# A change to a kernel

A Trainium2 kernel in raw Bass. Each change is traced through the code before it is run; then its result is given, and at the end why.

## The inputs

From the reference program:

~~~python
D_MODEL = 1024
BATCH = 1
SEQ = 256
DEPTH = 1
HEAD_DIM = 64
D_MIX = D_MODEL
GDN_HEADS = (D_MIX // 2) // HEAD_DIM
GDN_WIDTH = GDN_HEADS * HEAD_DIM
SWA_Q_HEADS = (D_MIX - GDN_WIDTH) // HEAD_DIM
SWA_KV_HEADS = 2
SWA_GROUP = SWA_Q_HEADS // SWA_KV_HEADS
SWA_WIDTH = SWA_Q_HEADS * HEAD_DIM
SWA_KV_WIDTH = SWA_KV_HEADS * HEAD_DIM
WINDOW = 128
CONV_WIDTH = 4
CHUNK = 64
D_FF = ((8 * D_MODEL // 3 + 255) // 256) * 256
PROJ_WIDTH = 4 * GDN_WIDTH + 2 * GDN_HEADS + SWA_WIDTH + 2 * SWA_KV_WIDTH
EPS = 1e-6
DEPTH_2 = 2
N_MIXERS = 2
N_HEADS = 16
HEAD_DIM_2 = D_MODEL // N_HEADS
CONV_WIDTH_2 = 3
BRANCHES = ((128, 1), (512, 4), (2048, 16))
NUM_BUCKETS = 32
MAX_DISTANCE = 2048
D_FF_2 = ((8 * D_MODEL // 3 + 255) // 256) * 256
NEG_INF = -1e30
_drawn_inputs = setup_inputs
def setup_inputs(seed=0):
    out = dict(first_inputs(seed))
    for name, value in second_inputs(seed + 1).items():
        if name != "x":
            out[name + "_2"] = value
    return out
def setup_inputs(seed=0):
    import zlib
    import numpy as np
    out = dict(_drawn_inputs(seed))
    spreads = {}
    factors = {'q_norm_w': 3.393, 'k_norm_w': 3.835, 'rel_bias_2': 3.025, 'sinks': 6.881}
    for name, (base, spread) in spreads.items():
        noise = np.random.default_rng([zlib.crc32(name.encode()), seed]).standard_normal(out[name].shape)
        drawn = base * np.exp(spread * noise) if base else spread * noise
        out[name] = __import__('jax').numpy.asarray(drawn.astype(out[name].dtype))
    for name, factor in factors.items():
        out[name] = (out[name] * factor).astype(out[name].dtype)
    return out
~~~

## The kernel

This version passes the check below. Parts that the changes do not touch are left out, as marked.

~~~python
from contextlib import ExitStack
import numpy as np
import concourse.bass as bass
from concourse import mybir
F32, F32R = mybir.dt.float32, mybir.dt.float32r
ALU, ACT, AX = mybir.AluOpType, mybir.ActivationFunctionType, mybir.AxisListType
P = 128
T = 256
TT = T // P
D = 1024
KD = D // P
FF = 2816
# ... lines 13 to 15 left out
BIG = 1e30
BLOCK = 2048
# ... lines 18 to 24 stand in the diff
CONV_BASE, CONV_OUT = 48, 60
QKV_BASE, ATT_OUT = 97, 109
N_WEIGHTS = 146
MOD_START = (0, 8, 16, 20, 24)
MOD_COLS = (0, 2048, 4096, 5120)
MOD_TOTAL = MOD_START[-1]
LOOP_W = 14
MOD_AT = ((0, 8), (LOOP_W, 12)) + tuple((FFN_BASE[0] + 3 * j + 2, 1) for j in (2, 3, 4, 5))
def raw_index(w):
    return w + sum(n for at, n in MOD_AT if at <= w)
STREAM_ORDER = [(raw_index(w), "w", w) for w in range(N_WEIGHTS)]
# ... lines 36 to 43 stand in the diff
    return FFN_BASE[f] + 3 * j + (4 if j < JF - 1 else 2)
def steps_of_pe():
    at, n = {}, 0
    for w in range(FFN_BASE[0]):
        n += 1
        at[w] = n
# ... lines 50 to 69 left out
    at = {w: w % 3 for w in range(FFN_BASE[0])}
# ... lines 71 to 78 left out
SLOT = slots()
# ... lines 80 to 84 left out
    out, at = {}, 0
# ... lines 86 to 89 left out
C_AT, N_CONST = columns(CONSTS)
N_FIRST = C_AT["ones"][1]
# ... lines 92 to 95 left out
BIG_INDEX = {n: i for i, (n, _) in enumerate(BIG_LIST)}
def big_reads(upto, engine):
# ... lines 98 to 104 stand in the diff
        self.gab_loaded = new("gab_loaded")
        self.t5_loaded = new("t5_loaded")
        self.t5_stored = new("t5_stored")
        self.tables_loaded = new("tables_loaded")
        self.out_stored = new("out_stored")
        self.pool_zeroed = new("pool_zeroed")
        self.c_act = new("c_act")
        self.mod_accumulated = new("mod_accumulated")
        self.mod_summed = new("mod_summed")
        self.mod_ready = new("mod_ready")
        self.dve_step = new("dve_step")
        self.act_step = new("act_step")
        self.hi_ready = new("hi_ready")
        self.lo_ready = new("lo_ready")
        self.block_used = new("block_used")
# ... lines 120 to 139 left out
        self.rstd_ready = new("rstd_ready")
        self.t_ready = new("t_ready")
        self.h_hi_ready = new("h_hi_ready")
        self.h_lo_ready = new("h_lo_ready")
# ... lines 144 to 222 left out
        self.t5_row = new("t5_row")
def build(nc, stream, x_in, consts_in, vectors_in, gab_in, t5_onehot, t5_log, rel_bias, out):
# ... lines 225 to 230 stand in the diff
        raw = sb("raw", [P, RING, BLOCK])
        w_hi = sb("w_hi", [P, RING, BLOCK], F32R)
        w_lo = sb("w_lo", [P, RING, BLOCK], F32R)
        x = sb("x_res", [P, KD, T])
        nt = sb("norm_tmp", [P, KD, T])
        h_hi = sb("h_hi", [P, KD, T], F32R)
        h_lo = sb("h_lo", [P, KD, T], F32R)
# ... lines 238 to 244 stand in the diff
        qk_w = sb("qk_w", [P, 1])
        root_tmp = sb("root_tmp", [P, 1])
        piece_sums = sb("piece_sums", [P, TT, 2])
        rrow = sb("rms_row", [P, T])
        rrow2 = sb("rms_row_squared", [P, T])
# ... lines 250 to 257 left out
        def vecs(name):
            a, b = V_AT[name]
            return vec[:, a:b]
        ident, tri, future, headsel, ones = (const(n) for n in ("ident", "tri", "future", "headsel", "ones"))
        level_mask = [consts[:, C_AT["levels"][0] + P * i:C_AT["levels"][0] + P * (i + 1)] for i in range(NEXP + 1)]
        with ExitStack() as one:
            def p1(name, shape, dt=F32):
                return sb(name, shape, dt, one)
            kqb = p1("keys_queries", [P, 12, T])
# ... lines 267 to 270 left out
            AT, X, qkT, XT = (p1(n, [P, 4, 4 * P]) for n in ("AT", "X_inv", "qkT", "XT"))
            inv_b = p1("inv_b", [P, 4 * 4 * P])
            inv_p = p1("inv_p", [P, 4 * 4 * P])
            qs = p1("qs", [P, 4, T])
            ks = p1("ks", [P, T])
# ... lines 276 to 279 left out
            gab_wl = p1("gab_wl", [P, KD * 16], F32R)
            gt = p1("gate_tmp", [P, 8, TT * 8])
            beta, g, Gs, coefk, coefq = (p1(n, [P, TT * 8]) for n in ("beta", "g", "Gs", "coefk", "coefq"))
            kds = p1("kds", [P, 2, 8])
            hs = p1("head_stat", [P, 3, TT * 16])
# ... lines 285 to 298 stand in the diff
        vT = inv_p[:, 0:1024].rearrange("p (a b) -> p a b", a=4)
        pad = inv_p[:, 1024:1024 + 2 * 259].rearrange("p (a b) -> p a b", a=2)
        cacc = XT[:, 0, :]
        u0, vn, r1 = inv_b[:, 0:512], inv_b[:, 512:1024], inv_b[:, 1024:1536]
        S1 = inv_b[:, 1536:1792]
# ... lines 304 to 325 left out
        mod_accs[3] = flat(sc2[:, :, :])[:, 0:BLOCK // 2]
        acc = ctx.enter_context(nc.psum_tensor("acc", [P, 2048], F32))
        A = [acc[:, 512 * i:512 * (i + 1)] for i in range(4)]
        B = [ctx.enter_context(nc.psum_tensor(f"bank{i}", [P, 512], F32)) for i in range(4, 8)]
        STAT = B[2]
# ... lines 331 to 336 left out
        HALF = P // 2
        def first_halves(ap, l):
            return ap.rearrange("p (n two c) -> p n two c", two=2, c=1 << l)[:, :, 0, :]
# ... lines 340 to 346 stand in the diff
        def low_of(w):
            return w_lo[:, SLOT[w], :] if SLOT[w] < 3 else w_lo2[:, SLOT[w] - 3, :]
        def gate_and_up(w, tiles):
            pair = tiles[SLOT[w] // 3][:, 0:2, :]
            return pair.rearrange("p two (k c) -> p two k c", k=KD)
# ... lines 352 to 354 left out
            return o_hi[:, 2 * (j % 2):2 * (j % 2) + 2, :], o_lo[:, 2 * (j % 2):2 * (j % 2) + 2, :]
# ... lines 356 to 368 stand in the diff
                else:
                    sp.wait_ge(s.staged_dve, 1)
                sp.dma_start(out[:, 4 * c:4 * c + 4, P * t:P * t + P],
                             stage[:, 4 * c:4 * c + 4, P * t:P * t + P]).then_inc(s.out_stored, 16)
# ... lines 373 to 378 stand in the diff
            pool.dma_start(t5_scratch.ap(), t5r[:, :]).then_inc(s.t5_stored, 16)
            four = lambda b: b.rearrange("p (i c) -> p i c", i=4)
            pool.wait_ge(s.masks_loaded, 16)
            pool.wait_ge(s.head_rms, 1)
            for gi in range(4):
                rk = hs[:, 2, 16 * (gi // 2):16 * (gi // 2) + 8].rearrange("p (i two) -> p i two", two=2)[:, :, gi % 2]
# ... lines 385 to 390 stand in the diff
                                   ALU.mult).then_inc(s.x_masked, 1)
# ... lines 392 to 405 stand in the diff
            pool.memset(cu[:, :, 0:2], 0.0).then_inc(s.pool_zeroed, 1)
            pool.wait_ge(s.tables_loaded, 32)
        @block.scalar
        def _(act):
            steps = [0]
            def link(ins):
                steps[0] += 1
# ... lines 413 to 426 stand in the diff
                act.activation(high_of(w), raw[:, r % RING, :], ACT.Copy).then_inc(s.hi_ready, 1)
            def squares(n):
                link(act.activation(root_tmp[:, :], ones, ACT.Sqrt))
# ... lines 430 to 435 stand in the diff
                act.activation(rms[:, :], inv[:, :], ACT.Sqrt).then_inc(s.rms_ready, 1)
# ... lines 437 to 461 stand in the diff
                act.activation(dest[w], cacc.rearrange("p (a b) -> p a b", a=2), ACT.Silu).then_inc(s.feature_ready, 1)
# ... lines 463 to 465 left out
            for w in range(6):
# ... lines 467 to 473 stand in the diff
                if w:
                    feature(w - 1)
                if w == 0:
                    act.wait_ge(s.gab_product, 1)
                    act.activation(gabT, B[0][0:16, 0:T], ACT.Copy).then_inc(s.gab_copied, 1)
                if w == 2:
# ... lines 480 to 482 left out
                    act.activation(gt[:, 4, 0:8], vecs("a_log"), ACT.Exp).then_inc(s.gate_exp, 1)
                    act.wait_ge(s.gate_dve, 2)
                    act.activation(gt[:, 5, :], gt[:, 7, :], ACT.Ln).then_inc(s.gate_exp, 1)
            two = lambda b: b.rearrange("p (a b) -> p a b", a=2)
            hi(8)
            feature(5)
            act.wait_ge(s.block_used, 7)
            act.activation(zT[:, 0:2, :], two(A[2]), ACT.Silu).then_inc(s.proj_evac, 1)
# ... lines 491 to 493 left out
            act.wait_ge(s.block_used, 8)
            act.activation(zT[:, 2:4, :], two(A[3]), ACT.Silu).then_inc(s.proj_evac, 1)
            act.wait_ge(s.decay_dve, 1)
            act.activation(kds[:, 1, :], kds[:, 0, :], ACT.Exp).then_inc(s.decay_act, 1)
            for w in (8, 9):
                hi(w + 2)
                act.wait_ge(s.block_used, w + 1)
                act.activation(qs[:, 2 * (w - 8):2 * (w - 8) + 2, :], two(A[w % 4]), ACT.Copy).then_inc(s.proj_evac, 1)
# ... lines 502 to 506 left out
            act.wait_ge(s.block_used, 11)
            act.activation(ks[:, :], A[2][:, 0:256], ACT.Copy).then_inc(s.proj_evac, 1)
            act.activation(swa_vT, A[2][:, 256:512], ACT.Copy).then_inc(s.proj_evac, 1)
# ... lines 510 to 518 left out
            def exps(a, sc):
                act.wait_ge(s.negmax_ready, a + 1)
                for hh in range(4):
                    for part, (c0, c1) in enumerate(((0, 256), (256, 384))):
                        act.activation(sc[:, hh, c0:c1], sc[:, hh, c0:c1], ACT.Exp,
                                       bias=soft[:, 1, 2 * hh + part:2 * hh + part + 1],
# ... lines 525 to 584 left out
            def silu(f, j, t):
# ... lines 586 to 588 left out
                act.activation(sg[:, T * t:T * t + T], B[t][:, 0:256], ACT.Silu,
                               scale=rms[:, t:t + 1] if f else 1.0).then_inc(s.silu_ready, 1)
# ... lines 591 to 660 left out
            for i in range(5):
# ... lines 662 to 668 left out
                if i < 4:
                    hi(w + 5)
                    hi(w + 6)
                    act.wait_ge(s.block_used, STEP[w + 2])
                    for t in range(TT):
                        act.activation(v2[:, i % 2, t, :], A[2][:, 256 * t:256 * t + 256], ACT.Copy, scale=rms[:, t:t + 1]).then_inc(s.v_scaled, 1)
# ... lines 675 to 687 left out
            for i, (c, t) in enumerate(BY_TOKENS[0:3]):
                act.wait_ge(s.y_turned, i + 1)
                act.activation(stage[:, 4 * c:4 * c + 4, P * t:P * t + P], Bs[(2, 3, 0)[i]].rearrange("p (k c) -> p k c", k=4),
                               ACT.Copy).then_inc(s.staged_act, 1)
        @block.vector
        def _(dve):
            steps = [0]
            def link(ins):
                steps[0] += 1
# ... lines 697 to 756 stand in the diff
                        low(k - 1)
                low(KD - 1)
            def residual(last):
                for m in range(KD):
                    if m < KD - 2:
                        dve.wait_ge(s.acc_tile_done, m // 2 + 1)
                    else:
                        dve.wait_ge(s.block_used, last + 1)
                    dve.scalar_tensor_tensor(out=x[:, m, :], in0=acc[:, 256 * m:256 * m + 256], scalar=gate1[:, m:m + 1], in1=x[:, m, :],
                                             op0=ALU.mult, op1=ALU.add).then_inc(s.x_ready, 1)
            dve.wait_ge(s.vectors_loaded, 16)
            dve.wait_ge(s.c_act, 1)
# ... lines 769 to 786 stand in the diff
                    dve.wait_ge(s.cum_ready, 1)
                    link(dve.tensor_copy(Gs[:, :], STAT[:, 32:48]))
                    dve.tensor_tensor(kds[:, 0, :], STAT[:, 48:56], Gs[:, 0:8], ALU.subtract).then_inc(s.decay_dve, 1)
                lo(w + 2)
                if w < 6:
# ... lines 792 to 795 left out
                    for mt in range(2):
                        o = cacc[:, 256 * mt:256 * mt + 256]
                        cw = V_AT["conv_w"][0] + 4 * (tile0 + mt)
                        dve.tensor_scalar(o, pad[:, mt, 0:256], vec[:, cw:cw + 1], None, ALU.mult).then_inc(s.dve_step, 1)
# ... lines 800 to 843 left out
            two = lambda b: b[:, :].rearrange("p (a b) -> p a b", a=2)
# ... lines 845 to 1005 left out
            def add_piece(r, i, c, t, last):
# ... lines 1007 to 1011 left out
                bank = acc_of[r][2 * c + t]
# ... lines 1013 to 1018 left out
                else:
                    dve.tensor_tensor(piece, bank, piece, ALU.add).then_inc(s.xt_done, 1)
            def turn(n, last):
                def low(k):
                    dve.wait_ge(s.h_hi_ready, 8 * n + 2 * (k // 2) + 2)
                    dve.scalar_tensor_tensor(out=h_lo[:, k, :], in0=turned(n, k), scalar=norm_scale[n][:, k:k + 1],
                                             in1=h_hi[:, k, :], op0=ALU.mult, op1=ALU.subtract).then_inc(s.h_lo_ready, 1)
# ... lines 1026 to 1046 left out
            def hid_low(f, j):
                high, low = hid_parts(j)
                dve.wait_ge(s.hid_hi_ready, JF * f + j + 1)
                dve.tensor_tensor(low.rearrange("p a b -> p (a b)"), B[2][:, :], high.rearrange("p a b -> p (a b)"),
                                  ALU.subtract).then_inc(s.hid_lo_ready, 1)
            def ffn(f, following):
                if f:
# ... lines 1054 to 1060 stand in the diff
                    if f == 0 and j in (2, 3, 4, 5):
                        accumulate(MOD_START[3] + j - 2)
                    lo(gate_block(f, j + 1) if j < JF - 1 else down_block(f, j))
# ... lines 1064 to 1071 left out
                    if f == 0 and j == 7:
                        modulation(3)
                    if j:
                        hid_low(f, j)
                if following:
# ... lines 1077 to 1083 stand in the diff
                    lo(w + 2)
                    lo(w + 3)
                    dve.wait_ge(s.row_copied, 1)
                    link(dve.tensor_tensor(rrow2[:, :], rrow[:, :], rrow[:, :], ALU.mult))
                lo(w + 4)
                dve.wait_ge(s.block_used, STEP[w + 1])
                link(dve.tensor_tensor(two(c_sb), two(conv_banks[i % 2][1]), both(rrow2[:, :]), ALU.mult))
                lo(w + 5)
                dve.wait_ge(s.block_used, STEP[w + 2])
                cu_in = cu[:, :, 2:T + 2]
                dve.tensor_tensor(cu_in, two(c_sb), two(conv_banks[i % 2][2]), ALU.mult).then_inc(s.cu_ready, 1)
# ... lines 1095 to 1109 left out
                dve.tensor_tensor(o_lo[:, 2 * i:2 * i + 2, :], yb, o_hi[:, 2 * i:2 * i + 2, :], ALU.subtract).then_inc(s.by_lo, 1)
# ... lines 1111 to 1117 left out
            for i in range(5):
# ... lines 1119 to 1135 left out
                if i < 4:
                    dve.wait_ge(s.block_used, STEP[w + 1])
                    dve.tensor_tensor(k2[:, i % 2, :, :], two(A[1]), both(rrow[:, :]), ALU.mult).then_inc(s.qk_scaled, 1)
# ... lines 1139 to 1167 left out
        def _(pe):
            def mm(o, l, r, start, stop):
                return pe.matmul(o, l, r, start=start, stop=stop, skip_group_check=True)
            def three(o, wh, wl, xh, xl, first, last):
# ... lines 1172 to 1177 stand in the diff
                wl = low_of(w).rearrange("p (k c) -> p k c", k=KD)
                order = [(k, mt) for k in range(KD) for mt in range(2)] if n is not None else \
                    [(k, mt) for mt in range(2) for k in range(KD)]
                for k, mt in order:
                    if n is not None and mt == 0:
                        if k == 2 and after_two is not None:
                            after_two()
                        pe.wait_ge(s.h_lo_ready, 8 * n + k + 1)
                    if halfway is not None and mt == 1 and k == 0:
                        halfway()
                    c = slice(P * mt, P * mt + P)
                    ins = three(bank[:, 256 * mt:256 * mt + 256], wh[:, k, c], wl[:, k, c], h_hi[:, k, :], h_lo[:, k, :],
                                k == 0 and mt == 0, k == KD - 1)
                ins.then_inc(s.block_used, 1)
            def row_block(w, oh_, ol_, k0, first=False, n=None, tiles=range(KD)):
                pe.wait_ge(s.lo_ready, w + 1)
                wh = high_of(w).rearrange("p (k c) -> p k c", k=2)
                wl = low_of(w).rearrange("p (k c) -> p k c", k=2)
# ... lines 1196 to 1204 left out
                if tiles[-1] == KD - 1:
                    ins.then_inc(s.block_used, 1)
            def token_rows(w, oh_, ol_, k0, banks, order=BY_FEATURES, first=False, r=None, halfway=None, before_last=None):
                pe.wait_ge(s.lo_ready, w + 1)
                wh = high_of(w).rearrange("p (k c) -> p k c", k=2)
                wl = low_of(w).rearrange("p (k c) -> p k c", k=2)
# ... lines 1211 to 1223 left out
                ins.then_inc(s.block_used, 1)
            def turn(n, half):
                pe.wait_ge(s.xt_done, 4 * (n - 2) + 2 * half + 2)
# ... lines 1227 to 1240 left out
            def rstd(n):
                pe.wait_ge(s.rms_ready, n + 1)
# ... lines 1243 to 1265 stand in the diff
                        o = STAT[:, col + t * width + 2 * i:col + t * width + 2 * i + 2]
                        ins = mm(o, src(i, t), headsel, True, True)
                return ins
            def wait_bank(w):
                v = w - 4
                if 0 <= v < 6:
                    pe.wait_ge(s.pad_ready, v + 1)
                elif v >= 6:
# ... lines 1274 to 1280 stand in the diff
                    pe.wait_ge(s.gab_lo, 1)
                    for k in range(KD):
                        a, b = gab_wh[:, 16 * k:16 * k + 16], gab_wl[:, 16 * k:16 * k + 16]
                        ins = three(B[0][0:16, 0:T], a, b, h_hi[:, k, :], h_lo[:, k, :], k == 0, k == KD - 1)
# ... lines 1285 to 1292 left out
                if w == 4:
                    pe.wait_ge(s.masks_loaded, 16)
# ... lines 1295 to 1297 left out
                    mm(STAT[:, 48:56], ones.broadcast_to([P, P]), g[:, 0:8], True, True).then_inc(s.cum_ready, 1)
# ... lines 1299 to 1425 left out
            for l in range(1, NEXP + 1):
# ... lines 1427 to 1437 left out
                for gi in range(4):
                    pe.wait_ge(s.p_copied, 4 * (l - 1) + gi + 1)
                    for i in range(4):
                        c = slice(P * i, P * i + P)
                        half = slice(HALF * i, HALF * i + HALF)
# ... lines 1443 to 1526 left out
            def gate_up(f, j, t, after_two=None):
                w, n = gate_block(f, j), 2 * f + 1
                wh, wl = gate_and_up(w, (w_hi, w_hi2)), gate_and_up(w, (w_lo, w_lo2))
                if t == 0:
                    pe.wait_ge(s.lo_ready, w + 2)
                if f + j:
                    pe.wait_ge(s.hid_ready, TT * (JF * f + j - 1) + t + 1)
                tok, bank = slice(P * t, P * t + P), two(B[t])
                for k in range(KD):
                    if j + t == 0:
                        if k == 2 and after_two is not None:
                            after_two()
                        pe.wait_ge(s.h_lo_ready, 8 * n + k + 1)
# ... lines 1540 to 1542 left out
                ins.then_inc(s.block_used, 1)
# ... lines 1544 to 1551 left out
            def x_by_tokens():
                for c, t in BY_FEATURES:
                    for i in range(4):
                        ins = pe.transpose(A[2 * c + t][:, P * i:P * i + P], x[:, 4 * c + i, P * t:P * t + P], ident)
# ... lines 1556 to 1562 stand in the diff
                for i in range(4):
                    at = 4 * half + i
# ... lines 1565 to 1610 left out
            for i in range(5):
# ... lines 1612 to 1615 left out
                if i < 4:
# ... lines 1617 to 1621 left out
                    wh = high_of(w + 2).rearrange("p (k c) -> p k c", k=KD)
                    wl = low_of(w + 2).rearrange("p (k c) -> p k c", k=KD)
# ... lines 1624 to 1674 left out
def lay_out(v):
# ... lines 1676 to 1682 left out
    w_in, w_out, ada = v["w_in"][0], v["w_out"][0], v["w_ada"][0]
    pair = np.concatenate([np.concatenate([r(64) + 64 * j, r(64) + 64 * (4 + j)]) for j in range(4)])
# ... lines 1685 to 1705 left out
    stream = []
    for _, kind, n in STREAM_ORDER:
# ... lines 1708 to 1710 left out
        part = max(i for i in range(4) if MOD_START[i] <= n)
        k, at = n - MOD_START[part], MOD_COLS[part]
# ... lines 1713 to 1753 left out
~~~

## The check

Each version is built for the chip and then run in the instruction-level simulator with its race detector on. The run must end, and the outputs must be finite and agree with the reference within bounds. A version can fail by a data race, a semaphore race, a deadlock, NaN or inf, wrong values, a read of memory that it has not written, or a refusal by the build. The simulator fills memory that was never written with NaN and refuses most reads of bytes that still belong to an earlier tile.

## Change 1, to the kernel above

~~~diff
--- before.py
+++ after.py
@@ -18,7 +18,7 @@
 RING = 3
 PER_LEVEL = (2, 2, 1, 1, 2, 1)
 OUTPUT_BLOCKS = 5
-WARM_MOD, WARM_NORM0, WARM_NORM1 = 16, 12, 6
+WARM_NORM1 = 6
 NEXP = 6
 W_IN, W_OUT = 0, 11
 FFN_BASE = [15, 64, 113]
@@ -36,8 +36,12 @@
 STREAM_ORDER += list(zip([r for r in range(N_WEIGHTS + MOD_TOTAL) if r not in {q for q, _, _ in STREAM_ORDER}],
                          ["mod"] * MOD_TOTAL, range(MOD_TOTAL)))
 STREAM_ORDER.sort()
-def mod_index(m):
-    return next(r for r, kind, n in STREAM_ORDER if kind == "mod" and n == m)
+LOADS = [(kind, n, r) for r, kind, n in STREAM_ORDER if kind == "w" or n >= MOD_START[1]]
+LOAD_AT = {(kind, n): i for i, (kind, n, _) in enumerate(LOADS)}
+def weight_load(w):
+    return LOAD_AT["w", w]
+def mod_load(m):
+    return LOAD_AT["mod", m]
 def gate_block(f, j):
     return FFN_BASE[f] + max(3 * j - 1, 0)
 def down_block(f, j):
@@ -98,7 +102,14 @@
     return sum(e == engine for _, e in BIG_LIST[:upto + 1])
 class Semaphores:
     def __init__(self, new):
-        self.x_loaded = new("x_loaded")
+        self.x_lower_loaded = new("x_lower_loaded")
+        self.x_upper_loaded = new("x_upper_loaded")
+        self.ada_used = new("ada_used")
+        self.rows_summed = new("rows_summed")
+        self.rows_copied = new("rows_copied")
+        self.x_scaled = new("x_scaled")
+        self.first_hi = new("first_hi")
+        self.first_lo = new("first_lo")
         self.vectors_loaded = new("vectors_loaded")
         self.consts_loaded = new("consts_loaded")
         self.masks_loaded = new("masks_loaded")
@@ -225,6 +236,7 @@
     t5_scratch = nc.dram_tensor("t5_scratch", (16, 384), F32, kind="Internal")
     with ExitStack() as ctx:
         s = Semaphores(lambda name: ctx.enter_context(nc.semaphore(name)))
+        ada_landed = [ctx.enter_context(nc.semaphore(f"ada_landed{i}")) for i in range(4)]
         raw_landed = [ctx.enter_context(nc.semaphore(f"raw_landed{i}")) for i in range(RING)]
         def sb(name, shape, dt=F32, stack=ctx):
             return stack.enter_context(nc.sbuf_tensor(name, shape, dt))
@@ -238,7 +250,8 @@
         zero_r = sb("zero_r", [P, 512], F32R)
         consts = sb("consts", [P, N_CONST])
         vec = sb("vec", [P, N_VEC])
-        c_act = sb("c_act_sb", [P, 8])
+        c_act = sb("c_act_sb", [P, 8, 32])
+        b_scale = sb("b_scale", [P, 8])
         mods = sb("mods", [P, 48])
         a1 = sb("a1", [P, 8])
         a2 = sb("a2", [P, 8])
@@ -285,14 +298,16 @@
             ss = p1("swa_stat", [P, 3, TT * 10])
             os_ = p1("out_stat", [P, 3, TT * 8])
             rb = p1("rel_bias_sb", [32, 16])
-            t5r = p1("t5_row_sb", [16, 384])
         sc1 = nt[:, 0:6, :].rearrange("p a b -> p (a b)").rearrange("p (h c) -> p h c", h=4)
         eg = pT1[:, :, :].rearrange("p a b -> p (a b)")[:, 0:512].rearrange("p (a b) -> p a b", a=4)
         flat = lambda b: b.rearrange("p a b -> p (a b)")
-        mod_accs = [inv_b[:, :], flat(kqb[:, 0:8, :]), flat(kqb[:, 8:12, :]), None]
+        mod_rows = [[inv_b[:, 1024 * i + 512 * u:1024 * i + 512 * u + 512] for u in range(2)] for i in range(2)]
+        ada_raw = [flat(AT), flat(qkT), flat(X), flat(kqb[:, 0:8, :])]
+        mod_accs = [None, flat(kqb[:, 0:8, :]), flat(kqb[:, 8:12, :]), None]
         gabT, swa_vT = pT1[0:16, 3, 0:T], pT1[:, 3, 0:T]
         oh = XT[0:32, 2, 0:384]
         t5l = XT[0:16, 3, 0:384]
+        t5r = XT[0:16, 1, 0:384]
         DT = X
         kT, qT, kbT = kqb[:, 0:4, :], kqb[:, 4:8, :], kqb[:, 8:12, :]
         head_sq = [X[:, w, :] for w in range(4)] + [qkT[:, w, :] for w in range(3)]
@@ -340,7 +355,7 @@
         def big(name):
             return BIGB[BIG_INDEX[name] % 3]
         norm_scale = [a1[:, :], a2[:, :], vecs("mix0"), vecs("ffn0"), vecs("mix1"), vecs("ffn1"), vecs("final")]
-        norm_shift = [mods[:, 0:8], mods[:, 24:32], None, None, None, None, None]
+        shift2 = mods[:, 24:32]
         gate1, gate2 = mods[:, 16:24], mods[:, 40:48]
         def high_of(w):
             return w_hi[:, SLOT[w], :] if SLOT[w] < 3 else w_hi2[:, SLOT[w] - 3, :]
@@ -356,13 +371,30 @@
         block = ctx.enter_context(nc.Block())
         @block.sync
         def _(sp):
-            def load(r):
-                if r >= RING:
-                    _, kind, n = STREAM_ORDER[r - RING]
-                    sp.wait_ge(s.lo_ready if kind == "w" else s.mod_accumulated, n + 1)
-                sp.dma_start(raw[:, r % RING, :], stream[r]).then_inc(raw_landed[r % RING], 16)
-            for r in range(N_WEIGHTS + MOD_TOTAL):
-                load(r)
+            def load(i):
+                if i >= RING:
+                    kind, n, _ = LOADS[i - RING]
+                    if kind == "w":
+                        sp.wait_ge(s.lo_ready, n + 1)
+                    else:
+                        sp.wait_ge(s.mod_accumulated, n - MOD_START[1] + 1)
+                sp.dma_start(raw[:, i % RING, :], stream[LOADS[i][2]]).then_inc(raw_landed[i % RING], 16)
+            def load_ada(half, i):
+                if half:
+                    sp.wait_ge(s.ada_used, i + 1)
+                k, c = 4 * (i % 2), 512 * half + (D if i < 2 else 0)
+                sp.dma_start(ada_raw[i].rearrange("p (k c) -> p k c", k=4),
+                             stream[k:k + 4, :, c:c + 512].rearrange("k p c -> p k c")).then_inc(ada_landed[i], 16)
+            sp.dma_start(x[:, 0:4, :], x_in[:, 0:4, :]).then_inc(s.x_lower_loaded, 16)
+            sp.dma_start(x[:, 4:8, :], x_in[:, 4:8, :]).then_inc(s.x_upper_loaded, 16)
+            for i in range(4):
+                load_ada(0, i)
+            load(0)
+            load(1)
+            for i in range(4):
+                load_ada(1, i)
+            for i in range(2, len(LOADS)):
+                load(i)
             for i, (c, t) in enumerate(BY_TOKENS):
                 if i < 3:
                     sp.wait_ge(s.staged_act, i + 1)
@@ -373,6 +405,7 @@
             sp.wait_ge(s.out_stored, 16 * 4)
         @block.gpsimd
         def _(pool):
+            pool.memset(c_act[:, :, :], 0.0).then_inc(s.pool_zeroed, 1)
             pool.memset(zero_r[:, :].bitcast(F32), 0.0).then_inc(s.pool_zeroed, 1)
             pool.memset(pad[:, :, 0:3], 0.0).then_inc(s.pool_zeroed, 1)
             pool.wait_ge(s.t5_row, 1)
@@ -385,6 +418,7 @@
                 pool.wait_ge(s.d_ready, gi + 1)
                 pool.tensor_tensor(four(DT[:, gi, :]), four(DT[:, gi, :]), rk.unsqueeze(2).broadcast_to([P, 4, P]),
                                    ALU.mult).then_inc(s.d_normed, 1)
+            pool.wait_ge(s.t5_stored, 16)
             for gi in range(4):
                 pool.wait_ge(s.big_read_dve, big_reads(BIG_INDEX[f"kk{gi}"], "dve"))
                 pool.tensor_tensor(four(XT[:, gi, :]), four(AT[:, gi, :]), level_mask[0].unsqueeze(1).broadcast_to([P, 4, P]),
@@ -392,14 +426,13 @@
             for l in range(1, NEXP + 1):
                 for gi in range(4):
                     if l == 1:
-                        pool.wait_ge(s.mod_summed, 1)
+                        pool.wait_ge(s.rows_summed, 4)
                     else:
                         pool.wait_ge(s.p_ready, 4 * (l - 2) + gi + 1)
                     pool.tensor_tensor(
                         Bm[:, gi, :].rearrange("p (i c) -> p i c", i=4),
                         AT[:, gi, :].rearrange("p (i c) -> p i c", i=4),
                         level_mask[l].unsqueeze(1).broadcast_to([P, 4, P]), ALU.mult).then_inc(s.b_ready, 1)
-            pool.wait_ge(s.t5_stored, 16)
             pool.wait_ge(s.x_ready, 8)
             pool.dma_start(t5[:, :, 0:256], bass.AP(t5_scratch, 0, [[1, P], [384, 16], [1, 256]])).then_inc(s.tables_loaded, 16)
             pool.dma_start(t5[:, :, 256:384], bass.AP(t5_scratch, 128, [[1, P], [384, 16], [1, 128]])).then_inc(s.tables_loaded, 16)
@@ -413,14 +446,13 @@
                 ins.then_inc(s.act_step, 1)
                 act.wait_ge(s.act_step, steps[0])
             act.dma_start(vec[:, :], vectors_in).then_inc(s.vectors_loaded, 16)
-            act.dma_start(x[:, :, :], x_in).then_inc(s.x_loaded, 16)
             act.dma_start(consts[:, 0:N_FIRST], consts_in[:, 0:N_FIRST]).then_inc(s.consts_loaded, 16)
             act.dma_start(gab_w[:, :], gab_in).then_inc(s.gab_loaded, 16)
             act.dma_start(oh, t5_onehot).then_inc(s.t5_loaded, 16)
             act.dma_start(rb[:, :], rel_bias).then_inc(s.t5_loaded, 16)
             act.dma_start(t5l, t5_log).then_inc(s.t5_loaded, 16)
             def hi(w):
-                r = raw_index(w)
+                r = weight_load(w)
                 act.wait_ge(raw_landed[r % RING], (r // RING + 1) * 16)
                 if FORMER[w] is not None:
                     act.wait_ge(s.block_used, STEP[FORMER[w]])
@@ -430,6 +462,8 @@
                 for m in range(KD):
                     if n:
                         act.wait_ge(s.x_ready, 8 * (n - 1) + m + 1)
+                    elif m % 4 == 0:
+                        act.wait_ge(s.x_upper_loaded if m else s.x_lower_loaded, 16)
                     act.activation(nt[:, m, :], x[:, m, :], ACT.Square).then_inc(s.squared, 1)
             def root(n):
                 act.wait_ge(s.inv_ready, n + 1)
@@ -437,25 +471,37 @@
                 if n in (2, 4):
                     act.wait_ge(s.rstd_ready, ROWED.index(n) + 1)
                     act.activation(rrow[:, :], B[3][:, 256:512], ACT.Copy).then_inc(s.row_copied, 1)
-            def h_high(n):
-                for k in range(KD):
+            def h_high(n, ks=range(KD)):
+                for k in ks:
                     act.wait_ge(s.t_ready, 8 * n + k + 1)
-                    if norm_shift[n] is not None:
-                        act.activation(h_hi[:, k, :], nt[:, k, :], ACT.Identity, bias=norm_shift[n][:, k:k + 1]).then_inc(s.h_hi_ready, 1)
+                    if n:
+                        act.activation(h_hi[:, k, :], nt[:, k, :], ACT.Identity, bias=shift2[:, k:k + 1]).then_inc(s.h_hi_ready, 1)
                     else:
                         act.activation(h_hi[:, k, :], nt[:, k, :], ACT.Copy).then_inc(s.h_hi_ready, 1)
             act.wait_ge(s.vectors_loaded, 16)
-            act.activation(c_act[:, :], vecs("c"), ACT.Silu).then_inc(s.c_act, 1)
-            act.wait_ge(s.x_loaded, 16)
+            act.wait_ge(s.pool_zeroed, 1)
+            act.activation(c_act[:, :, 0], vecs("c"), ACT.Silu).then_inc(s.c_act, 1)
             act.wait_ge(s.consts_loaded, 16)
             squares(0)
+            root(0)
+            def mod_rows_copy(half, u):
+                act.wait_ge(s.ada_used, 4 * half + 2 * u + 2)
+                act.activation(mod_rows[half][u], B[u][:, :], ACT.Copy).then_inc(s.rows_copied, 1)
+            mod_rows_copy(0, 0)
+            r = weight_load(0)
+            act.wait_ge(raw_landed[r % RING], (r // RING + 1) * 16)
+            for q in range(4):
+                act.activation(high_of(0)[:, 512 * q:512 * q + 512], raw[:, r % RING, 512 * q:512 * q + 512], ACT.Copy).then_inc(s.first_hi, 1)
+                if q == 1:
+                    mod_rows_copy(0, 1)
+            hi(1)
+            h_high(0, range(4))
+            act.dma_start(consts[:, N_FIRST:], consts_in[:, N_FIRST:]).then_inc(s.masks_loaded, 16)
             act.wait_ge(s.gab_loaded, 16)
             act.activation(gab_wh[:, :], gab_w[:, :], ACT.Copy).then_inc(s.gab_hi, 1)
-            root(0)
-            hi(0)
-            act.dma_start(consts[:, N_FIRST:], consts_in[:, N_FIRST:]).then_inc(s.masks_loaded, 16)
-            h_high(0)
-            hi(1)
+            mod_rows_copy(1, 0)
+            mod_rows_copy(1, 1)
+            h_high(0, range(4, KD))
             dest = [kT[:, 0:2, :], kT[:, 2:4, :], qT[:, 0:2, :], qT[:, 2:4, :], vT[:, 0:2, :], vT[:, 2:4, :]]
             def feature(w):
                 act.wait_ge(s.conv_done, w + 1)
@@ -467,7 +513,7 @@
                 hi(w + 2)
                 act.wait_ge(s.block_used, w + 1)
                 if w == 0:
-                    act.wait_ge(s.pool_zeroed, 2)
+                    act.wait_ge(s.pool_zeroed, 3)
                 if w:
                     act.wait_ge(s.conv_done, w)
                 act.activation(pad[:, :, 3:259], A[w % 4].rearrange("p (a b) -> p a b", a=2), ACT.Copy).then_inc(s.pad_ready, 1)
@@ -697,60 +743,72 @@
                 ins.then_inc(s.dve_step, 1)
                 dve.wait_ge(s.dve_step, steps[0])
             def lo(w):
-                dve.wait_ge(s.hi_ready, w + 1)
-                dve.tensor_tensor(low_of(w), raw[:, raw_index(w) % RING, :], high_of(w), ALU.subtract).then_inc(s.lo_ready, 1)
+                dve.wait_ge(s.hi_ready, w)
+                dve.tensor_tensor(low_of(w), raw[:, weight_load(w) % RING, :], high_of(w), ALU.subtract).then_inc(s.lo_ready, 1)
             def accumulate(m):
-                r = mod_index(m)
+                r = mod_load(m)
                 part = max(i for i in range(4) if MOD_START[i] <= m)
                 k = m - MOD_START[part]
                 mod_acc = mod_accs[part]
                 dve.wait_ge(raw_landed[r % RING], 16 * (r // RING + 1))
                 if k:
-                    dve.wait_ge(s.mod_accumulated, m)
+                    dve.wait_ge(s.mod_accumulated, m - MOD_START[1])
                 if part < 2:
                     if k == 0:
-                        dve.tensor_scalar(mod_acc, raw[:, r % RING, :], c_act[:, 0:1], None, ALU.mult).then_inc(s.mod_accumulated, 1)
+                        dve.tensor_scalar(mod_acc, raw[:, r % RING, :], c_act[:, 0, 0:1], None, ALU.mult).then_inc(s.mod_accumulated, 1)
                     else:
-                        dve.scalar_tensor_tensor(out=mod_acc, in0=raw[:, r % RING, :], scalar=c_act[:, k:k + 1],
+                        dve.scalar_tensor_tensor(out=mod_acc, in0=raw[:, r % RING, :], scalar=c_act[:, k, 0:1],
                                                  in1=mod_acc, op0=ALU.mult, op1=ALU.add).then_inc(s.mod_accumulated, 1)
                     return
                 lower, upper = raw[:, r % RING, 0:BLOCK // 2], raw[:, r % RING, BLOCK // 2:]
                 if k == 0:
-                    link(dve.tensor_scalar(mod_acc, lower, c_act[:, 0:1], None, ALU.mult))
+                    link(dve.tensor_scalar(mod_acc, lower, c_act[:, 0, 0:1], None, ALU.mult))
                 else:
-                    link(dve.scalar_tensor_tensor(out=mod_acc, in0=lower, scalar=c_act[:, 2 * k:2 * k + 1],
+                    link(dve.scalar_tensor_tensor(out=mod_acc, in0=lower, scalar=c_act[:, 2 * k, 0:1],
                                                   in1=mod_acc, op0=ALU.mult, op1=ALU.add))
-                dve.scalar_tensor_tensor(out=mod_acc, in0=upper, scalar=c_act[:, 2 * k + 1:2 * k + 2],
+                dve.scalar_tensor_tensor(out=mod_acc, in0=upper, scalar=c_act[:, 2 * k + 1, 0:1],
                                          in1=mod_acc, op0=ALU.mult, op1=ALU.add).then_inc(s.mod_accumulated, 1)
             def modulation(part):
-                dve.wait_ge(s.mod_summed, part + 1)
+                dve.wait_ge(s.mod_summed, part)
                 m0 = MOD_COLS[part] // P
                 n = (16, 16, 8, 8)[part]
                 b0 = V_AT["b_ada"][0] + m0
                 ins = dve.tensor_tensor(mods[:, m0:m0 + n], mod_bank[part][:, 480:480 + n], vec[:, b0:b0 + n], ALU.add)
                 if part % 2 == 0:
                     link(ins)
-                    a_scale, scale, norm_w = ((a1, mods[:, 8:16], "norm1"), None, (a2, mods[:, 32:40], "norm2"))[part]
-                    ins = dve.scalar_tensor_tensor(out=a_scale[:, :], in0=scale, scalar=1.0, in1=vecs(norm_w),
+                    ins = dve.scalar_tensor_tensor(out=a2[:, :], in0=mods[:, 32:40], scalar=1.0, in1=vecs("norm2"),
                                                    op0=ALU.add, op1=ALU.mult)
                 ins.then_inc(s.mod_ready, 1)
             def inverse_mean(n):
                 dve.wait_ge(s.sumsq_ready, n + 1)
                 link(dve.tensor_scalar(ms[:, :], B[3][:, 0:TT], 1.0 / D, EPS, ALU.mult, ALU.add))
                 dve.reciprocal(inv[:, :], ms[:, :]).then_inc(s.inv_ready, 1)
-            def h_parts(n):
-                dve.wait_ge(s.rstd_ready, n + 1)
+            def first_scaled(k):
+                dve.wait_ge(s.x_scaled, k + 1)
+                dve.tensor_scalar(nt[:, k, :], nt[:, k, :], a1[:, k:k + 1], mods[:, k:k + 1], ALU.mult, ALU.add).then_inc(s.t_ready, 1)
+            def first_low(k):
+                dve.wait_ge(s.h_hi_ready, k + 1)
+                dve.tensor_tensor(h_lo[:, k, :], nt[:, k, :], h_hi[:, k, :], ALU.subtract).then_inc(s.h_lo_ready, 1)
+            def first_scales(half):
+                c, at = slice(4 * half, 4 * half + 4), 480 + 8 * half
+                dve.wait_ge(s.rows_summed, 2 * half + 1)
+                link(dve.tensor_tensor(a1[:, c], STAT[:, at:at + 4], b_scale[:, c], ALU.add))
+                dve.tensor_tensor(a1[:, c], a1[:, c], vecs("norm1")[:, c], ALU.mult).then_inc(s.mod_ready, 1)
+            def first_shifts(half):
+                c, at = slice(4 * half, 4 * half + 4), 484 + 8 * half
+                dve.wait_ge(s.rows_summed, 2 * half + 2)
+                dve.tensor_tensor(mods[:, c], STAT[:, at:at + 4], vecs("b_ada")[:, c], ALU.add).then_inc(s.mod_ready, 1)
+                dve.wait_ge(s.mod_ready, 2 * half + 2)
+            def h_parts_2():
+                dve.wait_ge(s.rstd_ready, 2)
                 rstd = B[3][:, 256:512]
                 def scaled(k):
-                    dve.scalar_tensor_tensor(out=nt[:, k, :], in0=x[:, k, :], scalar=norm_scale[n][:, k:k + 1],
+                    dve.scalar_tensor_tensor(out=nt[:, k, :], in0=x[:, k, :], scalar=a2[:, k:k + 1],
                                              in1=rstd, op0=ALU.mult, op1=ALU.mult).then_inc(s.t_ready, 1)
                 def low(k):
-                    dve.wait_ge(s.h_hi_ready, 8 * n + k + 1)
-                    if norm_shift[n] is not None:
-                        dve.scalar_tensor_tensor(out=h_lo[:, k, :], in0=nt[:, k, :], scalar=norm_shift[n][:, k:k + 1],
-                                                 in1=h_hi[:, k, :], op0=ALU.add, op1=ALU.subtract).then_inc(s.h_lo_ready, 1)
-                    else:
-                        dve.tensor_tensor(h_lo[:, k, :], nt[:, k, :], h_hi[:, k, :], ALU.subtract).then_inc(s.h_lo_ready, 1)
+                    dve.wait_ge(s.h_hi_ready, 8 + k + 1)
+                    dve.scalar_tensor_tensor(out=h_lo[:, k, :], in0=nt[:, k, :], scalar=shift2[:, k:k + 1],
+                                             in1=h_hi[:, k, :], op0=ALU.add, op1=ALU.subtract).then_inc(s.h_lo_ready, 1)
                 for k in range(KD):
                     scaled(k)
                     if k >= 1:
@@ -769,18 +827,37 @@
             link(dve.tensor_scalar(qk_w[:, :], vecs("qn_w"), HD ** -0.5, None, ALU.mult))
             link(dve.tensor_copy(sink2[:, :, 0], vecs("sinks")))
             link(dve.tensor_copy(sink2[:, :, 1], vecs("sinks")))
-            for m in range(5):
-                accumulate(m)
+            link(dve.tensor_scalar(b_scale[:, :], vecs("b_ada")[:, 8:16], 1.0, None, ALU.add))
             inverse_mean(0)
+            dve.wait_ge(s.rstd_ready, 1)
+            for k in range(KD):
+                dve.tensor_tensor(nt[:, k, :], x[:, k, :], B[3][:, 256:512], ALU.mult).then_inc(s.x_scaled, 1)
+            def first_lows(quarters):
+                r = weight_load(0)
+                for q in quarters:
+                    part = slice(512 * q, 512 * q + 512)
+                    dve.wait_ge(s.first_hi, q + 1)
+                    dve.tensor_tensor(low_of(0)[:, part], raw[:, r % RING, part], high_of(0)[:, part],
+                                      ALU.subtract).then_inc(s.first_lo if q < 3 else s.lo_ready, 1)
+            first_scales(0)
+            first_lows((0, 1))
+            first_shifts(0)
+            for k in range(4):
+                first_scaled(k)
+                if k:
+                    first_low(k - 1)
+            first_low(3)
+            first_lows((2, 3))
+            lo(1)
             dve.wait_ge(s.gab_hi, 1)
             dve.tensor_tensor(gab_wl[:, :], gab_w[:, :], gab_wh[:, :], ALU.subtract).then_inc(s.gab_lo, 1)
-            for m in range(5, MOD_START[1]):
-                accumulate(m)
-            lo(0)
-            modulation(0)
-            dve.wait_ge(s.mod_ready, 1)
-            h_parts(0)
-            lo(1)
+            first_scales(1)
+            first_shifts(1)
+            for k in range(4, KD):
+                first_scaled(k)
+                if k > 4:
+                    first_low(k - 1)
+            first_low(KD - 1)
             for w in range(6):
                 if w == 5:
                     dve.wait_ge(s.masks_loaded, 16)
@@ -1054,7 +1131,7 @@
                     dve.wait_ge(s.rms_ready, 2 * f + 2)
                 else:
                     inverse_mean(1)
-                    h_parts(1)
+                    h_parts_2()
                 for j in range(JF):
                     if j:
                         lo(down_block(f, j - 1))
@@ -1077,7 +1154,7 @@
                     lo(following + 1)
             ffn(0, CONV_BASE)
             turn(2, CONV_BASE - 1)
-            dve.wait_ge(s.pool_zeroed, 3)
+            dve.wait_ge(s.pool_zeroed, 4)
             for i in range(4):
                 w = CONV_BASE + 3 * i
                 if i == 0:
@@ -1172,6 +1249,25 @@
                 mm(o, wh, xh, first, False)
                 mm(o, wh, xl, False, False)
                 return mm(o, wl, xh, False, last)
+            def column_half(w, bank, ks, after_two=None):
+                if w or ks[0]:
+                    pe.wait_ge(s.lo_ready, w + 1)
+                wh = high_of(w).rearrange("p (k c) -> p k c", k=KD)
+                wl = low_of(w).rearrange("p (k c) -> p k c", k=KD)
+                for k in ks:
+                    if k == 2 and after_two is not None:
+                        after_two()
+                    if w == 0 and k in (0, 2, 4):
+                        pe.wait_ge(s.first_lo, k // 2 + 1)
+                    elif w == 0 and k == 6:
+                        pe.wait_ge(s.lo_ready, 1)
+                    pe.wait_ge(s.h_lo_ready, k + 1)
+                    for mt in range(2):
+                        c = slice(P * mt, P * mt + P)
+                        ins = three(bank[:, 256 * mt:256 * mt + 256], wh[:, k, c], wl[:, k, c], h_hi[:, k, :], h_lo[:, k, :],
+                                    k == 0 and mt == 0, k == KD - 1)
+                if ks[-1] == KD - 1:
+                    ins.then_inc(s.block_used, 1)
             def column_block(w, bank, n=None, halfway=None, after_two=None):
                 pe.wait_ge(s.lo_ready, w + 1)
                 wh = high_of(w).rearrange("p (k c) -> p k c", k=KD)
@@ -1243,23 +1339,53 @@
                 for t in range(TT):
                     ins = mm(B[3][:, 256 + P * t:256 + P * t + P], rms[:, t:t + 1].broadcast_to([P, P]), ident, True, True)
                 ins.then_inc(s.rstd_ready, 1)
+            two = lambda b: b[:, :].rearrange("p (a b) -> p a b", a=2)
+            def ada(half, i):
+                pe.wait_ge(ada_landed[i], 16 * (half + 1))
+                if half and i % 2 == 0:
+                    pe.wait_ge(s.rows_copied, 1 + i // 2)
+                for k in range(4):
+                    ins = mm(B[i // 2][32 * k:32 * k + 32, :], c_act[:, 4 * (i % 2) + k, :],
+                             ada_raw[i][:, 512 * k:512 * k + 512], i % 2 == 0, i % 2 == 1)
+                ins.then_inc(s.ada_used, 1)
+            def row_sums(half, u):
+                pe.wait_ge(s.rows_copied, 2 * half + u + 1)
+                if half + u:
+                    pe.wait_ge(s.mod_ready, 2 * half + u)
+                for j in range(4):
+                    at = 480 + 8 * half + 4 * u + j
+                    ins = mm(STAT[:, at:at + 1], mod_rows[half][u][:, P * j:P * j + P], ones, True, True)
+                ins.then_inc(s.rows_summed, 1)
+            def warm(n):
+                for _ in range(n):
+                    mm(A[3], zero_r[:, 0:P], zero_r[:, :], True, True)
             pe.wait_ge(s.consts_loaded, 16)
+            pe.wait_ge(s.c_act, 1)
+            pe.wait_ge(s.pool_zeroed, 2)
+            ada(0, 0)
             sums(0)
+            ada(0, 1)
             rstd(0)
-            two = lambda b: b[:, :].rearrange("p (a b) -> p a b", a=2)
-            pe.wait_ge(s.mod_accumulated, 6)
-            pe.wait_ge(s.pool_zeroed, 1)
-            for _ in range(WARM_MOD):
-                mm(B[0][:, :], zero_r[:, 0:P], zero_r[:, :], True, True)
+            ada(0, 2)
+            pe.wait_ge(s.x_scaled, 1)
+            row_sums(0, 0)
+            ada(0, 3)
+            warm(4)
+            row_sums(0, 1)
+            warm(6)
+            column_half(0, A[0], range(4))
+            ada(1, 0)
+            ada(1, 1)
+            ada(1, 2)
+            row_sums(1, 0)
+            ada(1, 3)
+            column_half(1, A[1], range(4), lambda: row_sums(1, 1))
             def modulation(part, columns=range(16)):
-                pe.wait_ge(s.mod_accumulated, MOD_START[part + 1])
+                pe.wait_ge(s.mod_accumulated, MOD_START[part + 1] - MOD_START[1])
                 for j in columns:
                     ins = mm(mod_bank[part][:, 480 + j:481 + j], mod_accs[part][:, P * j:P * j + P], ones, True, True)
                 if columns[-1] == (15, 15, 7, 7)[part]:
                     ins.then_inc(s.mod_summed, 1)
-            modulation(0)
-            for _ in range(WARM_NORM0):
-                mm(B[0][:, :], zero_r[:, 0:P], zero_r[:, :], True, True)
             def head_sums(src, tiles, col, width):
                 for t in range(TT):
                     for i in range(tiles):
@@ -1274,7 +1400,10 @@
                     pe.wait_ge(s.proj_evac, v - 5)
             def project(w, halfway=None):
                 wait_bank(w)
-                column_block(w, A[w % 4], n=0 if w == 0 else None, halfway=halfway)
+                if w < 2:
+                    column_half(w, A[w], range(4, KD))
+                else:
+                    column_block(w, A[w % 4], halfway=halfway)
             for w in range(6):
                 project(w)
                 if w == 0:
@@ -1556,7 +1685,7 @@
                     ins.then_inc(s.xt_psum, 1)
             def spread(f, half):
                 if f == 0:
-                    pe.wait_ge(s.mod_ready, 4)
+                    pe.wait_ge(s.mod_ready, 7)
                 if half:
                     pe.wait_ge(s.bc_copied, f + 1)
                 v = gate2 if f == 0 else vecs("final")
~~~

### Trace

1. Hunks in order.
- Constants: drops `WARM_MOD` and `WARM_NORM0`.
- `LOADS`/`LOAD_AT`: the raw ring now skips mod blocks 0..7.
- Semaphores: `x_loaded` is split; adds `ada_used`, `rows_summed`, `rows_copied`, `x_scaled`, `first_hi`, `first_lo` and four `ada_landed`.
- SBUF: `c_act` becomes [P,8,32]; `b_scale` is new; `t5r` moves into `XT[0:16,1]`; `mod_rows` lies on `inv_b`; `ada_raw` lies on AT, qkT, X and `kqb[:,0:8]`.
- SP: loads x in halves, the first four ada pieces, ring loads 0 and 1, the other four ada pieces, then the rest of the ring.
- Pool: an extra memset, an earlier `t5_stored` wait, `rows_summed` 4 in place of `mod_summed` 1.
- ACT and DVE: the first norm is split into halves and block 0 into quarters; `mod_ready` and `mod_accumulated` counts shift.
- PE: ada matmuls into B[0] and B[1], `row_sums` into STAT 480..495, warm matmuls into A[3], `column_half` for blocks 0 and 1.

2. Ring arithmetic. `MOD_AT` starts with (0,8), so raw blocks 0..7 are mods 0..7 and weight 0 is raw 8. `LOADS` starts at weight 0, index 0, slot 0; weight 1 has slot 1. Load 3 waits `lo_ready` 1, which comes from quarter 3 of block 0, the last DVE reader. ACT's quarter reads precede it through `first_hi`. Mod 8 waits for no `mod_accumulated` count in `accumulate`; mod 9 waits 1; the loader waits n-8+1; PE part 1 waits 16-8=8 and part 3 waits 24-8=16. `mod_accs[0]` is None, and the printed calls that would index part 0 are removed. The counts agree.

3. `hi_ready`: block 0 no longer increments it, `hi(1)` makes it 1, and `lo(w)` waits w. The hand-written block 0 waits `first_hi` q+1 per quarter. Its `lo_ready` becomes 1 at q=3 and `lo(1)` makes 2. This matches `lo_ready, w + 1` on PE.

4. `ada_raw` contents. i=0 and 1 load columns D+512*half from blocks 0..3 and 4..7, which is the scale; i=2 and 3 load the shift. `MOD_COLS[0]` is 0 and the block is 2048 wide, so scale begins at 1024. Each view is 4x512 = 2048 floats per partition, the size of AT, X, qkT and `kqb[:,0:8,:]`. `flat(AT)` calls rearrange on an unsliced tensor; does the build take it? Bass gives `tensor.rearrange` beside `tensor[:, 0:128]` as forms of access, so nothing printed refutes it, though this is a small residual risk.

5. The ada matmul: lhsT is `c_act[:, 4*(i%2)+k, :]`, 128x32, rhs 128x512 fp32, output partitions 32k..32k+31. The Trainium skill's TensorE page allows output starts 0/32/64/96 as column tiles, and its PSUM page makes `first_mm` clear per bank and quadrant. Thus for i=0 the four starts touch four different quadrants, and i=1 accumulates on each. All 128 partitions of B[0] are written. Only column 0 of each `c_act` group is nonzero, so `row_sums` against `ones` adds exactly the eight products. Pool's memset precedes the Silu write through `pool_zeroed` 1, and PE waits both `c_act` 1 and `pool_zeroed` 2, the latter also covering `zero_r`.

6. Reuse of B[0] and B[1]. `mod_rows_copy(half,u)` waits `ada_used` 4*half+2u+2: 2, 4, 6, 8. `ada(1,0)` waits `rows_copied` 1 and `ada(1,2)` waits 2. While ACT copies B[0], PE writes B[1]. The later gab product writes B[0] after PE has passed `row_sums(1,0)`, which waits `rows_copied` 3. B[1]'s last copy is covered by `rows_copied` 4 in `row_sums(1,1)`. Refilling a raw buffer waits `ada_used` i+1, and each buffer has its own landing semaphore, 16 then 32, so no increments mix.

7. Could DVE read STAT while PE writes it? `row_sums(0,0)` gives `rows_summed` 1; `first_scales(0)` reads and ends with `mod_ready` 1; `row_sums(0,1)` waits 1. `first_shifts(0)` gives 2; `row_sums(1,0)` waits 2. `first_scales(1)` gives 3; `row_sums(1,1)` waits 3. After that, `first_shifts(1)` must read before h_lo 5, which PE needs in the second half of block 0. The bank alternates cleanly.

8. Deadlock walk, since waits now cross all engines.
- PE: `ada(0,0)`, sums, `ada(0,1)`, rstd, `ada(0,2)`. ACT reaches the first row copy after `root(0)`, which needs sums only. DVE scales x after rstd, releasing `row_sums(0,0)`.
- `ada(0,3)` then releases the copy ACT places after quarter 1, so `row_sums(0,1)` runs and `first_shifts(0)` proceeds; DVE's `first_lows((0,1))` needs only quarters already made.
- `first_low(0)` follows two scaled slices; ACT reaches `h_high(0, range(4))` after `hi(1)`. `column_half(0)` needs h_lo 1..4 and `first_lo` 1, 2.
- DVE reaches `gab_hi` after `lo(1)`, and ACT supplies it after its four high parts. `row_sums(1,0)` needs copy 3, which ACT makes next. `column_half(1)` needs `lo_ready` 2, already past on DVE, and calls `row_sums(1,1)` at k=2, needing `mod_ready` 3 and copy 4. Both are reachable. No cycle appears.

9. Split accumulation: `column_half(0)` has start only at k=0, mt=0, and stop at k=7. Between halves PE writes B[0], B[1], STAT and A[1], never A[0]. Warm uses A[3], whose real block starts afresh. Block 0's quarter q holds k=2q and 2q+1; waits at k=0,2,4 are `first_lo` 1,2,3 and k=6 is `lo_ready` 1. `block_used` still rises once per block.

10. First norm values. `b_scale` is b_ada[8:16] times 1.0 plus... the printed ops are `1.0, None, ALU.add`, so it is b_ada+1. Then a1=(sum+b+1)*norm1, and nt=x*rstd*a1+shift. The in-place a1 step has a `link` between its ops, and `first_shifts` ends by waiting `mod_ready` 2 or 4, covering a1 and mods. nt is overwritten by DVE only after rstd, which follows PE's sums over the squares. x is ordered for DVE through the same chain, both halves having been awaited at m=0 and m=4. h_low's subtraction is consistent with `ACT.Copy`.

11. Correction to step 10's loose wording: the immediate 1.0 is the only operand of the add, so the value is exactly b_ada+1.

12. Aliases. `inv_b` holds `mod_rows` until PE finishes `row_sums(1,1)`; Pool's level 1 waits `rows_summed` 4. AT, X, qkT and kqb are last read by PE before `block_used` 1, before any conv result. `t5r` in XT[:,1] is read by the Pool DMA, and Pool now waits `t5_stored` 16 before writing XT. Its DVE writer and any other early user of XT[:,1] are left out.

13. Remaining counts. Memsets are c_act 1, zero_r 2, pad 3, cu 4; ACT waits 3 and DVE waits 4. `mod_ready` is 4 after the first norm, then 5, 6, 7; spread waits 7. `mod_summed` is now 1 for part 1, matching DVE's wait on `part`. `c_act` and `b_scale` grow 1024 B per partition while `t5r` frees 1536 B in the first phase; the later phase's total cannot be formed.

14. Forecast: no fault follows from the printed lines. The riskiest new access is the repeated use of STAT by PE and DVE, closed by `pe.wait_ge(s.mod_ready, 2 * half + u)`. Remaining doubt rests on unseen XT users and builder checks on the new operands. The version should pass.

Verdict before the run: it passes the check (chance of passing: 72 in 100).

### Result

The version passed the check. It also gave the right result on a Trainium2 chip.

## Why change 1 passed

A near version failed with a semaphore race:

~~~text
SemaphoreRace: Activation (I-494) waits for semaphore $100 x_loaded >= 16, which can be met by SP (I-52) (incremented it to 16) and also by SP (I-53) (incremented it to 32): on hardware the wait may pass after either.
~~~

From that version to this one (the hunks that bear on the fault; 11 others are left out):

~~~diff
--- before.py
+++ after.py
@@ -104,5 +103,6 @@
 class Semaphores:
     def __init__(self, new):
-        self.x_loaded = new("x_loaded")
+        self.x_lower_loaded = new("x_lower_loaded")
+        self.x_upper_loaded = new("x_upper_loaded")
         self.ada_used = new("ada_used")
         self.rows_summed = new("rows_summed")
@@ -372,21 +374,25 @@
             def load(i):
                 if i >= RING:
-                    kind, n, pair = LOADS[i - RING]
+                    kind, n, _ = LOADS[i - RING]
                     if kind == "w":
                         sp.wait_ge(s.lo_ready, n + 1)
-                    elif kind == "mod":
+                    else:
                         sp.wait_ge(s.mod_accumulated, n - MOD_START[1] + 1)
-                    else:
-                        sp.wait_ge(s.ada_used, 4 * n + pair + 1)
-                kind, n, at = LOADS[i]
-                if kind == "ada":
-                    k, c = 4 * (at % 2), 512 * n + (D if at < 2 else 0)
-                    sp.dma_start(raw[:, i % RING, :].rearrange("p (k c) -> p k c", k=4),
-                                 stream[k:k + 4, :, c:c + 512].rearrange("k p c -> p k c")).then_inc(raw_landed[i % RING], 16)
-                else:
-                    sp.dma_start(raw[:, i % RING, :], stream[raw_index(n) if kind == "w" else at]).then_inc(raw_landed[i % RING], 16)
-            for c in range(2):
-                sp.dma_start(x[:, 4 * c:4 * c + 4, :], x_in[:, 4 * c:4 * c + 4, :]).then_inc(s.x_loaded, 16)
-            for i in range(len(LOADS)):
+                sp.dma_start(raw[:, i % RING, :], stream[LOADS[i][2]]).then_inc(raw_landed[i % RING], 16)
+            def load_ada(half, i):
+                if half:
+                    sp.wait_ge(s.ada_used, i + 1)
+                k, c = 4 * (i % 2), 512 * half + (D if i < 2 else 0)
+                sp.dma_start(ada_raw[i].rearrange("p (k c) -> p k c", k=4),
+                             stream[k:k + 4, :, c:c + 512].rearrange("k p c -> p k c")).then_inc(ada_landed[i], 16)
+            sp.dma_start(x[:, 0:4, :], x_in[:, 0:4, :]).then_inc(s.x_lower_loaded, 16)
+            sp.dma_start(x[:, 4:8, :], x_in[:, 4:8, :]).then_inc(s.x_upper_loaded, 16)
+            for i in range(4):
+                load_ada(0, i)
+            load(0)
+            load(1)
+            for i in range(4):
+                load_ada(1, i)
+            for i in range(2, len(LOADS)):
                 load(i)
             for i, (c, t) in enumerate(BY_TOKENS):
@@ -458,5 +464,5 @@
                         act.wait_ge(s.x_ready, 8 * (n - 1) + m + 1)
                     elif m % 4 == 0:
-                        act.wait_ge(s.x_loaded, 16 * (m // 4 + 1))
+                        act.wait_ge(s.x_upper_loaded if m else s.x_lower_loaded, 16)
                     act.activation(nt[:, m, :], x[:, m, :], ACT.Square).then_inc(s.squared, 1)
             def root(n):
~~~

The easiest place to break was the x load, now two DMAs issued back to back from SP. In the near version both incremented one semaphore: `.then_inc(s.x_loaded, 16)` inside `for c in range(2)`. ACT waited `16 * (m // 4 + 1)`, so 16 at m=0. The message names that wait (I-494) and says I-52 (to 16) and I-53 (to 32) can each meet it.

No wait orders the second DMA's increments after the first's. The Trainium skill's DMA page says that when two DMAs in flight share a semaphore, early engine completions of the later one can fill the count before the earlier has landed. It asks for one semaphore per in-flight slot. The first Square could then read lower x tiles that had not landed (not run).

Here `x_lower_loaded` and `x_upper_loaded` each get a single increment of 16, and `act.wait_ge(s.x_upper_loaded if m else s.x_lower_loaded, 16)` names the right one at m=0 and m=4. DVE's later x read is ordered through squares, sums and `rstd_ready`.

`ada_landed[i]` takes two DMAs, but the second waits `ada_used` i+1, after PE has consumed the first. The kernel before the change had one x DMA on `x_loaded`, so its wait of 16 had one source.

The trace in hindsight. The deciding check for the near fault was thin. Step 1 notes that `x_loaded` is split, and step 10 says both halves are awaited at m=0 and m=4, but no step asks whether one increment could meet the other's wait; step 6 puts that question only to the ada semaphores. Step 14 named the STAT alternation as riskiest; steps 7 and 8 do close it through `mod_ready` 1, 2, 3. The pass settles for the build step 4's doubt about `flat(AT)` and step 13's unformed space sum. Step 12's unseen early users of `XT[:,1]` rested on left-out lines; the race detector reported none.

To carry over. When one DMA is split into several in flight together, check that each partial wait has a semaphore only its own DMA increments, or that every increment it does not count is ordered after the wait or after the increments it counts; otherwise a shared count is safe to wait on only at its full total.
